# A change to a kernel

A Trainium2 kernel in Tile. Each change is traced through the code before it is run; then its result is given, and at the end why.

## The inputs

From the reference program:

~~~python
D_MODEL = 1024
BATCH = 1
SEQ = 256
DEPTH = 2
N_BRANCH = 4
HEAD_DIM = 64
BRANCH_WIDTH = D_MODEL // N_BRANCH
N_HEADS = BRANCH_WIDTH // HEAD_DIM
NORM_EPS = 1e-6
RW_DECAY_LORA = 64
RW_AAA_LORA = 64
RW_GATE_LORA = 128
RW_DECAY_SCALE = 0.606531
RW_LN_EPS = 64e-5
SB_BLOCK = 128
RET_CHUNK = 128
RET_GN_EPS = 1e-5
ROPE_BASE = 10000.0
CONV_WIDTH = 31
CONV_LN_EPS = 1e-5
D_FF = 2816
N_EXPERTS = 8
TOP_K = 2
D_FF_EXPERT = 1408
MOE_BLOCK = 256
RW_IN = 3 * BRANCH_WIDTH + RW_DECAY_LORA + RW_AAA_LORA + RW_GATE_LORA
SB_IN = 3 * BRANCH_WIDTH
RET_IN = 4 * BRANCH_WIDTH
CONV_IN = 2 * BRANCH_WIDTH
N_IN = RW_IN + SB_IN + RET_IN + CONV_IN
MIX_SPLITS = [RW_IN, RW_IN + SB_IN, RW_IN + SB_IN + RET_IN]
RW_SPLITS = [BRANCH_WIDTH, 2 * BRANCH_WIDTH, 3 * BRANCH_WIDTH,
             3 * BRANCH_WIDTH + RW_DECAY_LORA, 3 * BRANCH_WIDTH + RW_DECAY_LORA + RW_AAA_LORA]
RMS_EPS = 1e-6
ROPE_THETA = 500000.0
SSD_HEAD_DIM = 64
SSD_D_INNER = D_MODEL
SSD_GROUPS = 4
def setup_inputs(seed=0):
    out = dict(first_inputs(seed))
    for name, value in second_inputs(seed + 1).items():
        if name != "x":
            out[name + "_2"] = value
    return out
def setup_inputs(seed=0):
    import zlib
    import numpy as np
    out = dict(_drawn_inputs(seed))
    spreads = {}
    factors = {'rw_k_k': 3.319,
     'rw_ln_b': 8.0,
     'sb_q_norm': 2.706,
     'conv_b': 6.321,
     'conv_ln_b': 8.0,
     'even_conv_b_2': 6.727,
     'even_q_norm_2': 8.0,
     'even_k_norm_2': 8.0,
     'odd_norm_w_2': 6.285,
     'odd_q_norm_2': 8.0,
     'odd_k_norm_2': 8.0}
    for name, (base, spread) in spreads.items():
        noise = np.random.default_rng([zlib.crc32(name.encode()), seed]).standard_normal(out[name].shape)
        drawn = base * np.exp(spread * noise) if base else spread * noise
        out[name] = jnp.asarray(drawn.astype(out[name].dtype))
    for name, factor in factors.items():
        out[name] = (out[name] * factor).astype(out[name].dtype)
    return out
~~~

## The kernel

This version passes the check below. Parts that the changes do not touch are left out, as marked.

~~~python
import math
from contextlib import ExitStack
import numpy as np
import concourse.bacc as bacc
import concourse.bass as bass
import concourse.tile as tile
from concourse import mybir
from concourse.bass_utils import run_bass_kernel_spmd
F32 = mybir.dt.float32
F32R = mybir.dt.float32r
BF16 = mybir.dt.bfloat16
I32 = mybir.dt.int32
AF = mybir.ActivationFunctionType
ALU = mybir.AluOpType
AX = mybir.AxisListType
PSUM = bass.MemoryType.PSUM
T = 256
D = 1024
KT = 8
L = 2
NE = 8
FFT = 22
EFT = 11
NEG = -1.0e30
MR = 3
CONV_LAG = 2000
RW_SCALE = 0.606531
NEWTON = -0.703952253
SS_SCALE = 1.0 / (16.0 * -NEWTON ** 3)
def _const_tables():
# ... lines 31 to 44 left out
        same = i[:, None] // (2 * b) == i[None, :] // (2 * b)
# ... lines 46 to 68 left out
    c2 = {"pcos": tm(np.concatenate([co, co], 1)), "psin": tm(np.concatenate([-si, si], 1))}
    c3 = {"iota": np.broadcast_to(1000.0 + i[None, :], (128, 128)), "riota": np.broadcast_to(8.0 - np.arange(8)[None, :], (128, 8))}
    m = {}
    m["identb"] = np.eye(128)
# ... lines 73 to 105 left out
PE_ = {}
# ... lines 107 to 110 left out
    _n += _w
PE_N = _n
class _WS:
    def __init__(self, K, ap, w, spare=None):
        self.K, self.ap, self.w, self.i, self.spare = K, ap, w, 0, spare or {}
        self.raw, self.parts = [], []
        self.n_raw = self.n_parts = 0
    def ahead(self, n_raw, n_parts):
        K = self.K
        while self.n_raw < max(n_raw, n_parts):
            r = K.rawp.tile([128, 1024], F32, tag="raw", name=K.nm("raw"))
            K.nc.sync.dma_start(r, self.ap[self.n_raw])
            self.raw.append(r)
            self.n_raw += 1
        while self.n_parts < n_parts:
            if self.n_parts in self.spare:
                hi, lo = self.spare[self.n_parts]()
            else:
                hi = K.hlp.tile([128, 1024], F32R, tag="whi", name=K.nm("whi"))
                lo = K.hlp.tile([128, 1024], F32R, tag="wlo", name=K.nm("wlo"))
            K.split(self.raw.pop(0), hi, lo)
            self.parts.append((hi, lo))
            self.n_parts += 1
    def next(self):
        w, per = self.w, 1024 // self.w
        self.ahead(0, self.i // per + 1)
        hi, lo = self.parts[self.i // per]
        o = (self.i % per) * w
        self.i += 1
        return hi[:, o:o + w], lo[:, o:o + w]
def _bc(z, n):
    return z.unsqueeze(1).to_broadcast([z.shape[0], n, z.shape[-1]])
def _bc4(z, n):
    return z.unsqueeze(1).to_broadcast([z.shape[0], n, z.shape[1], z.shape[2]])
class _K:
    def __init__(self, tc, a, ctx, dbg=None):
        self.tc, self.nc, self.a, self.ctx, self.dbg = tc, tc.nc, a, ctx, dbg or {}
        nc = self.nc
        p = lambda name, **k: ctx.enter_context(tc.tile_pool(name=name, **k))
        self.cp = p("cp", bufs=1)
        self.xp = p("xp", bufs=1)
        self.rawp = p("rawp", bufs=4)
        self.hlp = p("hlp", bufs=3)
        self.pmm = p("pmm", bufs=3, space=PSUM)
        self.uid = 0
        self.clock, self.threads = 0.0, []
        self.held = {}
        self.x = self.xp.tile([128, 2, D], F32, name="x")
        self.ss = self.xp.tile([128, 2, 2], F32, name="ss")
        self.rs = self.xp.tile([128, 2, 2], F32, name="rs")
        xv = a["x"].rearrange("(t p) d -> p t d", t=2)
        nc.scalar.preload_act_table_set("exp_and_others")
        self.cst = self.cp.tile([128, C_N], F32, name="cst")
        for t in range(2):
            for q in range(2):
                s = slice(q * 512, q * 512 + 512)
                (nc.sync if q else nc.scalar).dma_start(self.x[:, t, s], xv[:, t, s])
            if t == 0:
                nc.sync.dma_start(self.cst[:, 0:128], a["cst"][:, 0:128])
        self.mb = self.cp.tile([128, M_N], BF16, name="mb")
        for t in range(2):
            for q in range(2):
                self.sumsq(t, q, self.mmt("sq").rearrange("p a b -> p (a b)"))
        self.masks_ready = False
    def ensure_masks(self, pool, tag):
        if not self.masks_ready:
            self.load_masks(self.mb, self.a["msk"], pool, tag)
            self.masks_ready = True
    def load_masks(self, dst, ap, pool, tag):
        n = dst.shape[-1]
        for o in range(0, n, 384):
            w = min(384, n - o)
            mt = pool.tile([128, 384], F32, tag=tag, bufs=2, name=self.nm("mt"))
            self.nc.gpsimd.dma_start(mt[:, :w], ap[:, o:o + w])
            self.nc.gpsimd.tensor_copy(dst[:, o:o + w], mt[:, :w])
    def nm(self, s):
        self.uid += 1
        return f"{s}_{self.uid}"
    def c(self, k):
        o, w = C_OFF[k]
        return self.cst[:, o:o + w]
    def m(self, k):
        o, w = M_OFF[k]
        return self.mb[:, o:o + w]
    def banks(self, ctx, **lanes):
        self.pmx = ctx.enter_context(self.tc.tile_pool(name=self.nm("pmx"), bufs=1, space=PSUM, reuse_waits="tile"))
        self.lanes, self.lane = lanes, "mx"
    def mx(self, name):
        return self.pmx.tile([128, 512], F32, tag=self.lane, bufs=self.lanes[self.lane], name=self.nm(name))
    def mx2(self, name):
        return self.mx(name).rearrange("p (f t) -> p f t", f=2)
    def mmt(self, name):
        return self.pmm.tile([128, 2, 256], F32, tag="mm", name=self.nm(name))
    def dump(self, key, t):
        if key in self.dbg:
            self.nc.gpsimd.dma_start(self.dbg[key], t)
    def split(self, src, hi, lo, scale=None):
        nc = self.nc
        if scale is None:
            return nc.scalar.activation(hi, src, AF.Copy), nc.vector.tensor_sub(lo, src, hi.bitcast(F32))
        else:
            nc.scalar.activation(hi, src, AF.Copy, scale=scale)
            nc.vector.scalar_tensor_tensor(lo, src, scale, hi.bitcast(F32), op0=ALU.mult, op1=ALU.subtract)
    def mm(self, out, lhsT, rhs, **kw):
        n = math.prod(rhs.shape[1:])
        rate = 4 if rhs.dtype == F32 or (rhs.dtype == F32R and n < 256) else 1
        self.clock += max(n, 64) * rate / 2400.0
        return self.nc.tensor.matmul(out, lhsT, rhs, **kw)
    def tr(self, out, z, ident=None):
        self.clock += 128 / 1200.0
        return self.nc.tensor.transpose(out, z, self.c("ident") if ident is None else ident)
    def mm3(self, out, lh, ll, rh, rl, start, stop):
        first = self.mm(out, lh, rh, start=start, stop=False)
        self.mm(out, lh, rl, start=False, stop=False)
        self.mm(out, ll, rh, start=False, stop=stop)
        return first
    def spawn(self, gen, lane="mx", wait=0.0):
        self.threads.append([gen, lane, self.clock + wait])
    def run(self, jobs):
        while True:
            for th in self.threads:
                if th[2] <= self.clock:
# ... lines 233 to 238 left out
                    break
            else:
                self.lane = "mx"
                w = next(jobs, self) if jobs is not None else True
# ... lines 243 to 248 left out
                else:
                    return
    def pool(self, units, k):
        lane, left = self.lane, 0
        def unit(u):
            nonlocal left
            yield from u
            left -= 1
# ... lines 257 to 263 left out
    def until(self, flag):
        while not flag():
            yield 0.3
    def gemm_f(self, ws, h, nk=KT):
        hh, hl = h
        ps = self.mmt("gf")
        for f in range(2):
            for k in range(nk):
                wh, wl = ws.next()
                self.mm3(ps[:, f, :], wh, wl, hh[:, k, :], hl[:, k, :], k == 0, k == nk - 1)
                yield
        return ps
    def gemm_t(self, ws, h, between=None, after=()):
        hh, hl = h
        many = isinstance(ws, list)
# ... lines 279 to 293 left out
    def overtake(self, key, ins):
        later = self.held.pop(key, None)
        if later is not None:
            self.tc.add_manual_dep(later.ins, ins.ins.name, mybir.DependencyInfo(
                mybir.DependencyClass.NoSync, mybir.DependencyReason.DATA), reason="issue order")
    def rsqrt(self, v, y, t):
        nc = self.nc
        yi = y.bitcast(I32)
        nc.vector.tensor_scalar(yi, v.bitcast(I32), -0.5, float(0x5F1FFFF9), op0=ALU.mult, op1=ALU.add)
        for c1, c0 in ((-0.703952253, 0.703952253 * 2.38924456), (-0.5, 1.5)):
            nc.vector.tensor_mul(t, v, y)
            nc.vector.scalar_tensor_tensor(t, t, c1, y, op0=ALU.mult, op1=ALU.mult)
            nc.vector.scalar_tensor_tensor(y, t, c0, y, op0=ALU.add, op1=ALU.mult)
        return y
    def sumsq(self, t, q, junk):
        self.nc.scalar.activation(junk, self.x[:, t, q * 512:q * 512 + 512], AF.Square, scale=SS_SCALE,
                                  accum_out=self.ss[:, t, q:q + 1])
    def inv_rms(self, t):
        nc = self.nc
        v, y, w = self.ss[:, t, 0:1], self.rs[:, t, 0:1], self.rs[:, t, 1:2]
        nc.vector.tensor_scalar(v, v, self.ss[:, t, 1:2], 1e-6 * D * SS_SCALE ** 2, op0=ALU.add, op1=ALU.add)
        nc.vector.tensor_scalar(y.bitcast(I32), v.bitcast(I32), -0.5, float(0x5F1FFFF9), op0=ALU.mult, op1=ALU.add)
        for c in (-2.38924456, -3.0 / NEWTON ** 2):
            nc.vector.tensor_scalar(w, y, v, y, op0=ALU.mult, op1=ALU.mult)
            nc.vector.scalar_tensor_tensor(y, w, c, y, op0=ALU.add, op1=ALU.mult)
        return y
    def norm_tiles(self):
        return tuple(self.xp.tile([128, KT, T], F32R, tag=n, name=self.nm(n)) for n in ("hh", "hl"))
    def gain_row(self, i, tile):
        (self.nc.scalar if i == 0 else self.nc.gpsimd).dma_start(tile, self.a["gains"][i:i + 1, :].to_broadcast([128, D]))
        return tile
    def norm_half(self, t, h, gain, xn):
# ... lines 326 to 342 left out
        return last
    def out_proj(self, ap, h, nk=KT, norm=True, out=None, skew=2, spare=()):
        nc = self.nc
        hh, hl = h
# ... lines 347 to 351 left out
            def products(t, k, w):
                s = slice(t * 128, t * 128 + 128)
                return self.mm3(ps[t], hh[k][:, s], hl[k][:, s], *w, k == 0, k == nk - 1)
            def finish(t):
                self.held["add"] = nc.vector.tensor_add(self.x[:, t, c], self.x[:, t, c], ps[t])
                if out is not None:
                    nc.sync.dma_start(out.rearrange("(t p) d -> p t d", t=2)[:, t, c], self.x[:, t, c])
                elif norm:
                    self.sumsq(t, q, ps[t])
# ... lines 361 to 375 left out
    def mix_layer(self, l):
        nc, tc = self.nc, self.tc
        with ExitStack() as ctx:
            p = lambda name, **k: ctx.enter_context(tc.tile_pool(name=self.nm(name), reuse_waits="tile", **k))
# ... lines 380 to 383 left out
            c1t = bp.tile([128, C1_N], F32, name="c1t")
            lora = bp.tile([128, 768], F32, name="lora")
            grow = self.gain_row(2 * l, gp.tile([128, D], F32, tag="gth", name=self.nm("grow")))
            par = bp.tile([128, P1_N], F32, name="par1")
# ... lines 388 to 395 left out
            hp = bp.tile([128, 96], F32, name="hp")
# ... lines 397 to 410 left out
            xn = gp.tile([128, 2, D], F32, tag="gth", name=self.nm("xn"))
            h = self.norm_tiles()
            brt = lambda tag: lp.tile([128, 2, 2, T], F32R, tag=tag, name=self.nm("br"))
            br, gth = [None] * 4, [None] * 4
            def jobs():
                last = self.norm_half(0, h, grow, xn)
                vret = bp.tile([128, 2, 256], F32, name="vret")
                vsb = bp.tile([128, 2, 256], F32, name="vsb")
                pr, sp = gp.tile([128, 2, D], F32R, tag="gth", name=self.nm("gth")), (lambda: (pr[:, 0], pr[:, 1]))
# ... lines 420 to 424 left out
                rk = lp.tile([128, 4, T], F32, tag="C", name="rk")
                vpg = bp.tile([128, 4, T], F32, name="vpg")
# ... lines 427 to 436 left out
                up = bp.tile([128, 2, T + 30], F32, name="up")
                nc.gpsimd.memset(up[:, :, 0:30], 0.0)
                ps = yield from self.gemm_f(wf, h)
                ua = lp.tile([128, 2, 256], F32, tag="E", name="ua")
                nc.scalar.activation(ua, ps, AF.Copy)
                ps = yield from self.gemm_f(wf, h)
                th = self.tp.tile([128, 2, 256], F32, tag="w0", name=self.nm("th"))
                nc.scalar.activation(th, ps, AF.Tanh, scale=0.5)
                nc.vector.scalar_tensor_tensor(up[:, :, 30:], th, 1.0, ua, op0=ALU.add, op1=ALU.mult)
                cy = self.conv(up, lp.tile([128, 2, T], F32, tag="E", name="cy"), dwh, g("cb"))
                wt = _WS(self, wi[20:24], 256)
                qk = lp.tile([128, 2, 2, 256], F32, tag="A", name="sbqk")
# ... lines 449 to 453 left out
                rq = lp.tile([128, 2, 2, 256], F32, tag="B", name="rq")
# ... lines 455 to 457 left out
                gs = bp.tile([128, 2, 256], F32, name="gs")
                th = self.tp.tile([128, 2, 256], F32, tag="w0", name=self.nm("th"))
# ... lines 460 to 463 left out
                for i in (3, 2, 1):
                    gth[i] = gp.tile([128, 2, D], F32, tag="gth", name=self.nm("gth")).rearrange(
# ... lines 466 to 471 left out
            def others(qk, vsb, vret, cy):
                yield from self.sbreak(l, qk, vsb, qg8, g("kg"), brt, br)
                yield from self.until(lambda: ret)
                yield from self.retention(l, ret[0][0], vret, ret[0][1], gnh, brt, br)
                yield from self.conv_norm(l, cy, clwh, clbh, brt, br)
            def merge():
                ws = _WS(self, self.a[f"w_merge_{l}"], 128)
                mg, mh, ml = gth[3], [], []
                for fp in range(4):
                    s = slice(2 * fp, 2 * fp + 2)
                    o = mg[:, s, :]
                    for i in (3, 2, 1, 0):
                        if i:
                            gt = gth[i][:, s, :]
                        else:
                            gt = self.tp.tile([128, 2, T], F32, tag=("hs", "hc")[fp % 2], name=self.nm("g0"))
# ... lines 488 to 493 left out
                    m = self.rp.tile([128, 2, 2, T], F32R, tag=("MB", "Tn", "Tt", "AR")[fp], name=self.nm("m"))
# ... lines 495 to 498 left out
                pair = lambda *t: lambda: [lp.tile([128, D], F32R, tag=n, name=self.nm("wx")) for n in t]
# ... lines 500 to 502 left out
    def headnorm(self, ps, n, pool, eps):
        nc = self.nc
        t2 = lambda tag, shape: pool.tile(shape, F32, tag=tag, name=self.nm(tag))
        H = [128, n, 64]
        ps = ps.rearrange("p (h e) -> p h e", e=64)
        bch = lambda z: z.unsqueeze(2).to_broadcast(H)
        m, v, y, t = (t2(k, [128, n]) for k in ("hm", "hv", "hy", "ht"))
        nc.vector.reduce_sum(m, ps, axis=AX.X)
# ... lines 511 to 520 left out
    def rwkv(self, l, rk, vpg, lora, g, a0h, kah, kac, brt, br):
        nc, rp = self.nc, self.rp
        mm = self.mm
# ... lines 524 to 526 left out
        t5 = lambda tag, shape: rp.tile(shape, F32, tag=tag, name=self.nm(tag))
        FT = [128, 2, T]
        CH = [128, 2, 2, 128]
# ... lines 530 to 536 left out
        ps = self.mx2("lw")
        for c in range(2):
            mm(ps[:, c, :], tw[:, c * 128:(c + 1) * 128], w2, start=True, stop=True)
        nc.scalar.activation(sg, ps, AF.Tanh, scale=0.5)
# ... lines 541 to 555 left out
        ps = self.mx2("aa")
# ... lines 557 to 560 left out
        ps = self.mx2("vt")
# ... lines 562 to 581 left out
        AR = t5("AR", [128, 2, 2, 2, 128])
# ... lines 583 to 587 left out
        MB = t5("MB", [128, 2, 4, 128])
# ... lines 589 to 613 left out
        ps = self.mx2("bon")
# ... lines 615 to 619 left out
        BK = t5("BK", [128, 2, 256])
        ps = self.mx2("bk")
# ... lines 622 to 626 left out
        W = t5("WG", [128, 2, 4, 64])
# ... lines 628 to 667 left out
        for c in range(2):
            G = t5("WG", [128, 4, 3, 128])
# ... lines 670 to 715 left out
            def turn(c, yn):
                ps = self.mx2("yT")
                for f in range(2):
                    self.tr(ps[:, f, 0:128], yn[:, f * 128:f * 128 + 128])
                    nc.scalar.activation(y[:, f, c * 128:c * 128 + 128], ps[:, f, 0:128], AF.Identity,
                                         scale=g("lnw")[:, f:f + 1], bias=g("lnb")[:, f:f + 1])
            def later(c, yn):
                turn(c, yn)
                yield 0.0
# ... lines 725 to 737 left out
    def sbreak(self, l, qk, vsb, qg8, kg, brt, br):
        nc, mm = self.nc, self.mm
        t5 = lambda tag, shape, **k: self.tp.tile(shape, F32, tag=tag, name=self.nm(tag), **k)
# ... lines 741 to 793 left out
    def retention(self, l, rq, vret, gs, gnh, brt, br):
        nc, mm = self.nc, self.mm
        t5 = lambda tag, shape, **k: self.tp.tile(shape, F32, tag=tag, name=self.nm(tag), **k)
# ... lines 797 to 809 left out
        def values(h, e):
            hs = slice(h * 64, h * 64 + 64)
            mm(o[:, 0, hs], e[:, 0:128], vret[:, 0, hs], start=h == 0, stop=True, **kw)
            mm(o[:, 1, hs], e[:, 128:256], vret[:, 0, hs], start=False, stop=False, **kw)
            mm(o[:, 1, hs], e[:, 256:384], vret[:, 1, hs], start=False, stop=True, **kw)
# ... lines 815 to 828 left out
        ps = self.mx2("rT")
# ... lines 830 to 837 left out
    def conv(self, up, y, dwh, cb):
        nc = self.nc
        for f in range(2):
            nc.gpsimd.tensor_scalar(y[:, f, :], up[:, f, 0:T], dwh[:, f * 31:f * 31 + 1], cb[:, f:f + 1],
                                    op0=ALU.mult, op1=ALU.add)
        with self.tc.high_priority(-CONV_LAG):
            for j in range(1, 31):
                for f in range(2):
                    nc.vector.scalar_tensor_tensor(y[:, f, :], up[:, f, j:j + T], dwh[:, f * 31 + j:f * 31 + j + 1], y[:, f, :],
                                                   op0=ALU.mult, op1=ALU.add)
        return y
    def conv_norm(self, l, y, clwh, clbh, brt, br):
        nc = self.nc
        t5 = lambda tag, shape, **k: self.tp.tile(shape, F32, tag=tag, name=self.nm(tag), **k)
        ps = self.mx2("cT")
        for t in range(2):
            for f in range(2):
                self.tr(ps[:, t, f * 128:f * 128 + 128], y[:, f, t * 128:t * 128 + 128])
        m, v, ry, rt = (t5(n, [128, 2]) for n in ("cm", "cv", "cr", "ct"))
        yn = t5("hc", [128, 2, 256])
        for t in range(2):
# ... lines 859 to 863 left out
        nc.vector.tensor_scalar(v, v, 1.0 / 256.0, 1e-5, op0=ALU.mult, op1=ALU.add)
        rs = self.rsqrt(v, ry, rt)
        for t in range(2):
            nc.vector.tensor_scalar(yn[:, t, :], ps[:, t, :], m[:, t:t + 1], rs[:, t:t + 1], op0=ALU.add, op1=ALU.mult)
        yield 3.5
        ps = self.mx2("cT2")
# ... lines 870 to 881 left out
    def ffn_layer(self, l):
        nc, tc = self.nc, self.tc
        with ExitStack() as ctx:
            p = lambda name, **k: ctx.enter_context(tc.tile_pool(name=self.nm(name), reuse_waits="tile", **k))
            self.banks(ctx, mx=5)
            fp, pad, lp, tp = p("fp", bufs=1), p("pad", bufs=1), p("lp", bufs=1), p("ft", bufs=2)
            gain = self.gain_row(2 * l + 1, fp.tile([128, D], F32, name="grow"))
            xn = fp.tile([128, 2, D], F32, name="xn")
            h = self.norm_tiles()
            pad.tile([128, 24 * 256], F32, name="pad")
            uh = lp.tile([128, FFT, T], F32R, name="uh")
            ul = lp.tile([128, FFT, T], F32R, name="ul")
            pair = lambda pool=fp: [pool.tile([128, D], F32R, tag="wx", bufs=4, name=self.nm("wx")) for n in range(2)]
            late = lambda: pair(lp)
            def jobs():
                last = self.norm_half(0, h, gain, xn)
                w13 = self.a["ffn_w13"]
                first = []
                for ps in (yield from self.gemm_t([_WS(self, w13[2 * i:2 * i + 2], 256, {1 - i: pair}) for i in range(2)], h,
                                                  lambda: self.norm_half(1, h, gain, xn), last)):
                    t = tp.tile([128, 2, 128], F32, tag="t", name=self.nm("t"))
                    nc.scalar.activation(t, ps[:, :, 0:128], AF.Silu)
                    nc.vector.tensor_mul(t, t, ps[:, :, 128:256])
                    first.append(t)
                ws = _WS(self, w13[4:], 128)
                for j in range(2, FFT):
                    ps = yield from self.gemm_f(ws, h)
                    if j == 2:
                        for i, t in enumerate(first):
                            pt = self.mx("ut")
                            for q in range(2):
                                self.tr(pt[:, q * 128:q * 128 + 128], t[:, q, :])
                            self.split(pt[:, 0:T], uh[:, i, :], ul[:, i, :])
                    t = tp.tile([128, T], F32, tag="t", name=self.nm("t"))
                    nc.scalar.activation(t, ps[:, 0, :], AF.Silu)
                    nc.vector.tensor_mul(t, t, ps[:, 1, :])
                    self.split(t, uh[:, j, :], ul[:, j, :])
                k = lambda z: [z[:, j, :] for j in range(FFT)]
                yield from self.out_proj(self.a["ffn_w2"], (k(uh), k(ul)), FFT, spare=(late, late))
            self.run(jobs())
    def moe_layer(self, l):
        nc, tc = self.nc, self.tc
        mm = self.mm
        with ExitStack() as ctx:
            p = lambda name, **k: ctx.enter_context(tc.tile_pool(name=self.nm(name), reuse_waits="tile", **k))
            self.banks(ctx, mx=5)
            mp = p("mp", bufs=1)
            self.ep, self.e2, self.lp = (p(n, bufs=1) for n in ("me", "me2", "lp"))
            t5 = lambda name, shape, dt=F32: mp.tile(shape, dt, name=self.nm(name))
            rt = t5("rt", [128, KT, NE])
            nc.gpsimd.dma_start(rt, self.a["router"].rearrange("p (k e) -> p k e", k=KT))
            io = t5("io", [128, C3_N])
            nc.gpsimd.dma_start(io, self.a["cst3"])
            riota = io[:, 128:136]
            self.ensure_masks(self.e2, "scr")
            grow = t5("grow", [128, D])
            self.gain_row(2 * l + 1, grow)
            full = self.ep.tile([128, KT, T], F32, tag="pa", name="hfull")
            hn = self.ep.tile([128, 2, D], F32, tag="Xh", bufs=2, name="hn")
            hth = self.xp.tile([128, 2, D], F32R, tag="hh", name=self.nm("hth"))
            htl = self.xp.tile([128, 2, D], F32R, tag="hl", name=self.nm("htl"))
            msk, posx, gw = t5("msk", [128, 2, NE], BF16), t5("posx", [128, 2, NE]), t5("gw", [128, 2, NE])
            def route(t, lg):
                c1 = lambda n: t5(n, [128, 1])
                cand, l2 = t5("cand", [128, NE]), t5("l2", [128, NE])
                ms, ohs = [], []
                for r in range(2):
                    m, best, oh = c1("m"), c1("best"), t5("oh", [128, NE])
                    nc.vector.reduce_max(m, lg, axis=AX.X)
                    nc.vector.scalar_tensor_tensor(cand, lg, m, riota, op0=ALU.is_equal, op1=ALU.mult)
                    nc.vector.reduce_max(best, cand, axis=AX.X)
                    nc.vector.tensor_scalar(oh, cand, best, None, op0=ALU.is_equal)
                    if r == 0:
                        nc.vector.scalar_tensor_tensor(l2, oh, NEG, lg, op0=ALU.mult, op1=ALU.add)
                        lg = l2
                    ms.append(m)
                    ohs.append(oh)
                nc.vector.tensor_add(msk[:, t, :], ohs[0], ohs[1])
                e2, g1, g2 = c1("e2"), c1("g1"), c1("g2")
                nc.scalar.activation(e2, ms[0], AF.Exp, scale=-1.0, bias=ms[1])
                nc.vector.tensor_scalar(g1, e2, 1.0, None, op0=ALU.add)
                nc.vector.reciprocal(g1, g1)
                nc.vector.tensor_mul(g2, e2, g1)
                nc.vector.tensor_scalar(gw[:, t, :], ohs[0], g1, None, op0=ALU.mult)
                nc.vector.scalar_tensor_tensor(gw[:, t, :], ohs[1], g2, gw[:, t, :], op0=ALU.mult, op1=ALU.add)
            for t in range(2):
                rs = self.inv_rms(t)
                lg = self.mx("lg")[:, 0:NE]
                for q in range(2):
                    c = slice(q * 512, q * 512 + 512)
# ... lines 972 to 979 left out
                        self.overtake(("mm", q), ti)
                    s = slice(t * 128, t * 128 + 128)
                    fi = nc.scalar.activation(full[:, 4 * q:4 * q + 4, s], ps, AF.Copy)
                    for k in range(4 * q, 4 * q + 4):
                        mm(lg, full[:, k, s], rt[:, k, :], start=k == 0, stop=k == KT - 1)
                route(t, lg)
            with tc.issue_after(fi.ins), tc.issue_after(xi.ins):
                for t in range(2):
                    self.split(hn[:, t], hth[:, t], htl[:, t])
            ps = self.mx("pos")
            mm(ps[:, 0:8], self.m("strict"), msk[:, 0, :], start=True, stop=True)
# ... lines 991 to 993 left out
            mm(ps[:, 16:24], self.m("onesb"), msk[:, 1, :], start=False, stop=True)
            nc.vector.scalar_tensor_tensor(posx, msk, 1000.0, ps[:, 0:16].rearrange("p (t e) -> p t e", t=2),
                                           op0=ALU.mult, op1=ALU.add)
            cmx, cmi = t5("cmx", [1, 1]), t5("cmi", [1, 1], I32)
            nc.vector.reduce_max(cmx, ps[0:1, 16:24], axis=AX.X)
            nc.vector.tensor_copy(cmi, cmx)
            _, (rv,) = nc.values_load_multi_w_load_instructions(cmi[0:1, 0:1], min_val=0, max_val=T,
                                                               skip_runtime_bounds_check_because="a count of at most 256 tokens")
            iota = io[:, 0:128]
            io2 = t5("io2", [128, 128])
            nc.vector.tensor_scalar(io2, iota, 128.0, None, op0=ALU.add)
            streams = lambda: (_WS(self, self.a[n], w) for n, w in (("moe_w13", 256), ("moe_w2", 512)))
            most = self.moe_pass(hth, htl, iota, posx, gw, *streams(), "", True)
            next(most)
            with tc.If(rv > 128):
                for _ in self.moe_pass(hth, htl, io2, posx, gw, *streams(), "o"):
                    pass
            for _ in most:
                pass
    def moe_pass(self, hth, htl, iota, posx, gw, w13, w2, own, norm=False):
        nc = self.nc
        mm = self.mm
        t5 = lambda tag, shape, dt=F32, pool=self.lp, **k: pool.tile(shape, dt, tag=tag, name=self.nm(tag), **k)
        P = t5(own + "pa", [128, 2, NE, 128], F32R, self.ep if norm else self.lp)
        PT = t5(own + "PT", [128, NE, T], F32R)
        gsl = t5(own + "gsl", [128, NE])
        X = {}
        def prepare(e):
            for e in (e, e + 1):
                ps = self.mx("pt")[:, 0:T]
                for t in range(2):
                    nc.vector.tensor_scalar(P[:, t, e, :], iota, posx[:, t, e:e + 1], None, op0=ALU.is_equal)
                    pw = t5("pw", [128, 128], bufs=4)
                    nc.vector.tensor_scalar(pw, iota, posx[:, t, e:e + 1], gw[:, t, e:e + 1], op0=ALU.is_equal, op1=ALU.mult)
                    self.tr(ps[:, t * 128:(t + 1) * 128], pw)
                scr = t5("scr", [128, T], F32, self.e2, bufs=2)
                nc.scalar.activation(scr, ps, AF.Copy, accum_out=gsl[:, e:e + 1])
                nc.vector.tensor_scalar(PT[:, e, :], ps, 0.0, None, op0=ALU.is_gt)
            e -= 1
            X[e // 2] = [t5(own + n, [128, KT, 256], F32R, q if norm else self.lp, bufs=2 if norm else 1)
                         for n, q in (("Xh", self.ep), ("Xl", self.e2))]
            for k in range(0, KT, 2):
                for src, dst in zip((hth, htl), X[e // 2]):
                    ps = self.mx2("xg")
                    for j in range(2):
                        for t in range(2):
                            mm(ps[:, j, :], src[:, t, (k + j) * 128:(k + j + 1) * 128],
                               P[:, t, e:e + 2, :].rearrange("p e j -> p (e j)"), start=t == 0, stop=t == 1)
                    nc.scalar.activation(dst[:, k:k + 2, :], ps, AF.Copy)
        def scatter(e, ys):
            for t in range(2):
                for q in range(2):
                    c = slice(q * 512, q * 512 + 512)
                    ps = self.mx("sc")
                    for n in range(2):
                        pt = PT[:, e + n, t * 128:t * 128 + 128]
                        mm(ps, pt, ys[n][0][:, c], start=n == 0, stop=False)
                        mm(ps, pt, ys[n][1][:, c], start=False, stop=n == 1)
                    add = nc.vector.tensor_add(self.x[:, t, c], self.x[:, t, c], ps)
                    if norm and e == NE - 2:
                        self.held["add"] = add
                    if norm and e == NE - 2:
                        self.sumsq(t, q, ps)
        prepare(0)
        yield
        ys, todo = [], None
        for e in range(NE):
            Xh, Xl = X[e // 2]
            es = slice((e % 2) * 128, (e % 2) * 128 + 128)
            uh = t5("uh", [128, EFT, 128], F32R, bufs=2)
            ul = t5("ul", [128, EFT, 128], F32R, bufs=2)
            def turn(u, j0, n):
                pt = self.mx("ut").rearrange("p (j t) -> p j t", j=4)
                for j in range(n):
                    self.tr(pt[:, j, :], u[:, j, :])
                self.split(pt[:, :n], uh[:, j0:j0 + n, :], ul[:, j0:j0 + n, :])
            late = None
            for j0 in range(0, EFT, 2):
                n = min(2, EFT - j0)
                ps = self.mmt("eg")
                for j in range(n):
                    for k in range(KT):
                        wh, wl = w13.next()
                        self.mm3(ps[:, j, :], Xh[:, k, es], Xl[:, k, es], wh, wl, k == 0, k == KT - 1)
                u = t5("u", [128, 2, 128], bufs=2)
                nc.scalar.activation(u[:, :n], ps[:, :n, 0:128], AF.Silu)
                nc.vector.tensor_mul(u[:, :n], u[:, :n], ps[:, :n, 128:256])
                if late:
                    turn(*late)
                late = (u, j0, n)
                if j0 == 0 and todo:
                    scatter(*todo)
                    todo = None
                if j0 == 4 and e % 2 and e + 1 < NE:
                    prepare(e + 1)
            yp = [self.mx("ye") for _ in range(2)]
            for k in range(EFT):
                if k == EFT - 4:
# ... lines 1092 to 1106 left out
    def qk_tables(self, bp, g, names, c2):
        nc = self.nc
        pc = c2[:, 0:32].rearrange("p (t e) -> p t e", t=2)
        ps = c2[:, 32:64].rearrange("p (t e) -> p t e", t=2)
        out = []
        for n in names:
            tb = bp.tile([128, 2, 2, 16], F32, name=self.nm("rtab"))
# ... lines 1114 to 1119 left out
    def qk_norm(self, ps, tab, tp):
        nc = self.nc
        pc, psn, gain = tab
        t5 = lambda tag, shape, **k: tp.tile(shape, F32, tag=tag, name=self.nm(tag), **k)
# ... lines 1124 to 1141 left out
    def qk_turn(self, z, dst):
        q, (_, _, gain) = z
        pt = self.mx2("qkT")
        for f in range(2):
            for t in range(2):
                self.tr(pt[:, f, t * 128:(t + 1) * 128], q[:, 4 * t + 2 * f:4 * t + 2 * f + 2, :])
        self.nc.scalar.activation(dst, pt, AF.Identity, scale=gain)
    def block2_pools(self, ctx):
        nc, tc = self.nc, self.tc
        p = lambda name, **k: ctx.enter_context(tc.tile_pool(name=self.nm(name), reuse_waits="tile", **k))
        bp, lp, tp = (p(n, bufs=1) for n in ("b2", "lp", "t2"))
        par = bp.tile([128, PE_N], F32, name="par2")
        nc.gpsimd.dma_start(par, self.a["par2"])
        c2 = bp.tile([128, C2_N], F32, name="c2")
        nc.gpsimd.dma_start(c2, self.a["cst2"])
        g = lambda k: par[:, PE_[k][0]:PE_[k][0] + PE_[k][1]]
        return bp, lp, tp, g, c2
    def even_layer(self):
        nc = self.nc
        mm = self.mm
        with ExitStack() as ctx:
            self.banks(ctx, mx=5)
            bp, lp, tp, g, c2 = self.block2_pools(ctx)
            t5 = lambda name, shape, dt=F32, **k: bp.tile(shape, dt, name=self.nm(name), **k)
            t6 = lambda tag, shape, **k: tp.tile(shape, F32, tag=tag, name=self.nm(tag), **k)
# ... lines 1167 to 1188 left out
            mixh, mixl = (lp.tile([128, 12, T], F32R, name=self.nm(n)) for n in ("mixh", "mixl"))
# ... lines 1190 to 1214 left out
            def turn(q):
                xst = st["xst"]
                for t in range(2):
                    ps = self.mx("xst")
                    for k in range(4):
                        self.tr(ps[:, k * 128:(k + 1) * 128], xs[:, 4 * q + k, t * 128:(t + 1) * 128])
                    nc.vector.tensor_mul(xst[:, t, q * 512:q * 512 + 512].rearrange("p (h e) -> p h e", e=64),
                                         ps.rearrange("p (h e) -> p h e", e=64),
                                         dtk[:, t, 8 * q:8 * q + 8].unsqueeze(2).to_broadcast([128, 8, 64]))
                    yield 0.2
# ... lines 1225 to 1234 left out
                    def values(hd, e):
                        j = hd % 4
                        s, f, hs = slice(64 * (j % 2), 64 * (j % 2) + 64), j // 2, slice(hd * 64, hd * 64 + 64)
                        mm(yp[s, f, :], xst[:, 0, hs], e[:, 0:256], start=True, stop=False)
                        mm(yp[s, f, 128:256], xst[:, 1, hs], e[:, 256:384], start=False, stop=True)
# ... lines 1240 to 1284 left out
            def later(z, dst, wait):
                yield wait
                self.qk_turn(z, dst)
            def jobs():
                last = self.norm_half(0, h, grow, xn)
                ws = _WS(self, we[0:1], 128)
                def heads(hf):
                    qT, kT, V = (lp.tile([128, 6, T] if n != "v" else [128, 2, 3, 256], F32, tag=n, bufs=2, name=self.nm(n))
# ... lines 1293 to 1308 left out
                def steps0():
                    ps = self.mmt("dt")[:, 0, :]
                    for k in range(KT):
                        wh, wl = ws.next()
                        self.mm3(ps, wh, wl, h[0][:, k, :], h[1][:, k, :], k == 0, k == KT - 1)
                        yield
                    nc.vector.tensor_scalar(dtT, ps[0:16, :], g("dtb")[0:16, :], None, op0=ALU.add)
                    nc.vector.tensor_scalar(zc, dtT, 40.0, None, op0=ALU.min)
                    nc.vector.tensor_sub(dtT, dtT, zc)
                    self.spawn(steps())
# ... lines 1319 to 1347 left out
                def final():
                    yield from self.until(lambda: "dil0" in st)
                    yield from scan()
                    yield from self.dilated(1, *qkv1, nd, gs, mixh, mixl, t6, st)
# ... lines 1352 to 1359 left out
            pair = lambda: [lp.tile([128, D], F32R, tag=n, bufs=2, name=self.nm("wx")) for n in "qk"]
# ... lines 1361 to 1377 left out
    def dilated(self, hf, qT, kT, V, nd, gs, mixh, mixl, t6, st):
        nc, mm = self.nc, self.mm
# ... lines 1380 to 1382 left out
        def unit(sl, q):
# ... lines 1384 to 1387 left out
            for b in range(q + 1):
                S = self.mx("s")
# ... lines 1390 to 1395 left out
            P = t6("P", [128, 768], bufs=2)[:, 0:384 * (q + 1)]
            self.softmax_parts(banks, 384, t6("mx", [128, 2], bufs=2), t6("den", [128, 2], bufs=2), P)
            yield 2.2 + 1.0 * q
            PT = t6("PT", [128, 768], bufs=2)[:, 0:384 * (q + 1)]
# ... lines 1400 to 1409 left out
        yield from self.pool([unit(sl, q) for sl in range(4) for q in range(2)], 2)
# ... lines 1411 to 1415 left out
    def odd_layer(self, out=None):
        nc, mm = self.nc, self.mm
        with ExitStack() as ctx:
            self.banks(ctx, mx=5)
            bp, lp, tp, g, c2 = self.block2_pools(ctx)
            t5 = lambda name, shape, dt=F32, **k: bp.tile(shape, dt, name=self.nm(name), **k)
            t6 = lambda tag, shape, **k: tp.tile(shape, F32, tag=tag, name=self.nm(tag), **k)
# ... lines 1423 to 1429 left out
            t5 = lambda name, shape, dt=F32, **k: lp.tile(shape, dt, name=self.nm(name), **k)
# ... lines 1431 to 1434 left out
            def attention(n, qT, kT, V):
                yield from self.until(lambda: n == 0 or n - 1 in st)
                op = self.mx2("mo")
                def unit(hd):
                    s, f = slice(64 * (hd % 2), 64 * (hd % 2) + 64), hd // 2
                    hs = slice(hd * 64, hd * 64 + 64)
                    S = self.mx("ms")
# ... lines 1442 to 1445 left out
                    P = t6("P", [128, 384], bufs=3)
# ... lines 1447 to 1454 left out
                    PT = t6("PT", [128, 384], bufs=3)
# ... lines 1456 to 1465 left out
            def later(z, dst, wait):
                yield wait
                self.qk_turn(z, dst)
            k = lambda z, a, b: [z[:, j, :] for j in range(a, b)]
            def jobs():
                last = self.norm_half(0, h, grow, xn)
                for n in range(4):
# ... lines 1473 to 1479 left out
                    V = t5("V", [128, 2, 256], bufs=2, tag="v")
# ... lines 1481 to 1496 left out
    def store(self, out):
        self.nc.sync.dma_start(out.rearrange("(t p) d -> p t d", t=2), self.x)
def _fm(v):
    return np.ascontiguousarray(np.asarray(v).reshape(-1, 128).T)
def _blocks(w, n, order="f"):
    k, c = w.shape
    b = w.reshape(k // 128, 128, c // n, n)
    b = b.transpose(1, 2, 0, 3) if order == "f" else b.transpose(1, 0, 2, 3)
    return np.ascontiguousarray(b.reshape(128, -1, min(1024, b[0].size)).transpose(1, 0, 2))
# ... lines 1506 to 1524 left out
        lo = np.zeros((128, 768), np.float32)
# ... lines 1526 to 1568 left out
NAMES = (
# ... lines 1570 to 1574 left out
def _body(K, out):
    K.mix_layer(0)
    K.ffn_layer(0)
    K.mix_layer(1)
    K.moe_layer(1)
    K.even_layer()
    K.odd_layer(out)
def kernel(**inputs):
    f = _pack({n: np.asarray(inputs[n]) for n in NAMES})
    nc = bacc.Bacc("TRN2", target_bir_lowering=False, num_devices=1)
    a = {n: nc.dram_tensor(f"in_{n}", v.shape, mybir.dt.from_np(v.dtype), kind="ExternalInput").ap() for n, v in f.items()}
    out = nc.dram_tensor("out_x", (T, D), F32, kind="ExternalOutput").ap()
    with tile.TileContext(nc, schedule_with_timeline_sim=True) as tc:
        with ExitStack() as ctx:
            _body(_K(tc, a, ctx), out)
    r = run_bass_kernel_spmd(nc, [{f"in_{n}": v for n, v in f.items()}], core_ids=[0])
    return np.asarray(r.results[0]["out_x"]).reshape(1, T, D)
~~~

## The check

Each version is built for the chip and then run in the instruction-level simulator with its race detector on. The run must end, and the outputs must be finite and agree with the reference within bounds. A version can fail by a data race, a semaphore race, a deadlock, NaN or inf, wrong values, a read of memory that it has not written, or a refusal by the build. The simulator fills memory that was never written with NaN and refuses most reads of bytes that still belong to an earlier tile. Tile gives a tile its slot at its first write; tiles of one tag take their slots in the order in which the code first writes them, while other ready work may be reordered; a deadlock over slots is found when the kernel is built. The race detector takes semaphore waits and drains, with what follows from them, as order. Queue order serves between TensorE's matmuls and transposes, except in the row-tile case below; on another engine it does not order a compute instruction's write after an earlier compute instruction's read, whatever the distance. It also counts as data races, when nothing orders them, two engines on one PSUM bank and 32-partition quadrant, reads included; two matmuls from different row tiles of one tiling mode into one bank and quadrant; and two Pool instructions in which different Q7 cores both read or both write the same 16 partitions, the cores being counted from each operand's start partition. A wait on an engine's compute instruction covers its earlier compute instructions. Most reads of SBUF or PSUM bytes last written under another tensor's name are refused, padding included.

## Change 1, to the kernel above

~~~diff
--- before.py
+++ after.py
@@ -980,8 +980,8 @@
                         self.overtake(("mm", q), ti)
                     s = slice(t * 128, t * 128 + 128)
                     fi = nc.scalar.activation(full[:, 4 * q:4 * q + 4, s], ps, AF.Copy)
-                    for k in range(4 * q, 4 * q + 4):
-                        mm(lg, full[:, k, s], rt[:, k, :], start=k == 0, stop=k == KT - 1)
+                for k in range(KT):
+                    mm(lg, full[:, k, s], rt[:, k, :], start=k == 0, stop=k == KT - 1)
                 route(t, lg)
             with tc.issue_after(fi.ins), tc.issue_after(xi.ins):
                 for t in range(2):
@@ -1011,18 +1011,21 @@
             for _ in most:
                 pass
     def moe_pass(self, hth, htl, iota, posx, gw, w13, w2, own, norm=False):
-        nc = self.nc
+        nc, tc = self.nc, self.tc
         mm = self.mm
         t5 = lambda tag, shape, dt=F32, pool=self.lp, **k: pool.tile(shape, dt, tag=tag, name=self.nm(tag), **k)
         P = t5(own + "pa", [128, 2, NE, 128], F32R, self.ep if norm else self.lp)
         PT = t5(own + "PT", [128, NE, T], F32R)
         gsl = t5(own + "gsl", [128, NE])
         X = {}
-        def prepare(e):
+        def prepare(e, after=None):
             for e in (e, e + 1):
                 ps = self.mx("pt")[:, 0:T]
                 for t in range(2):
-                    nc.vector.tensor_scalar(P[:, t, e, :], iota, posx[:, t, e:e + 1], None, op0=ALU.is_equal)
+                    pi = nc.vector.tensor_scalar(P[:, t, e, :], iota, posx[:, t, e:e + 1], None, op0=ALU.is_equal)
+                    if after:
+                        tc.add_manual_dep(pi.ins, after.ins.name, mybir.DependencyInfo(
+                            mybir.DependencyClass.NoSync, mybir.DependencyReason.DATA), reason="issue order")
                     pw = t5("pw", [128, 128], bufs=4)
                     nc.vector.tensor_scalar(pw, iota, posx[:, t, e:e + 1], gw[:, t, e:e + 1], op0=ALU.is_equal, op1=ALU.mult)
                     self.tr(ps[:, t * 128:(t + 1) * 128], pw)
@@ -1055,6 +1058,8 @@
                     if norm and e == NE - 2:
                         self.sumsq(t, q, ps)
         prepare(0)
+        if norm:
+            w13.ahead(3, 2)
         yield
         ys, todo = [], None
         for e in range(NE):
@@ -1077,7 +1082,7 @@
                         self.mm3(ps[:, j, :], Xh[:, k, es], Xl[:, k, es], wh, wl, k == 0, k == KT - 1)
                 u = t5("u", [128, 2, 128], bufs=2)
                 nc.scalar.activation(u[:, :n], ps[:, :n, 0:128], AF.Silu)
-                nc.vector.tensor_mul(u[:, :n], u[:, :n], ps[:, :n, 128:256])
+                ui = nc.vector.tensor_mul(u[:, :n], u[:, :n], ps[:, :n, 128:256])
                 if late:
                     turn(*late)
                 late = (u, j0, n)
@@ -1085,7 +1090,7 @@
                     scatter(*todo)
                     todo = None
                 if j0 == 4 and e % 2 and e + 1 < NE:
-                    prepare(e + 1)
+                    prepare(e + 1, ui)
             yp = [self.mx("ye") for _ in range(2)]
             for k in range(EFT):
                 if k == EFT - 4:
~~~

### Trace

1. The diff in order.
 - Hunk 1 (`moe_layer`): the eight router matmuls into `lg` move out of the `q` loop and run after both halves. Touched: one `mx` bank, `full`, `rt`.
 - Hunk 2: `moe_pass` binds `tc`. `prepare` gains `after`, names the DVE write `pi`, and adds a NoSync edge from it when `after` is given. Touched: `P`, DVE order.
 - Hunk 3: after `prepare(0)` the `norm` pass calls `w13.ahead(3, 2)`. Touched: `rawp` tag `raw` (4 slots), `hlp` tags `whi` and `wlo` (3 slots each).
 - Hunk 4: the product with the gate is named `ui`.
 - Hunk 5: `prepare(e + 1, ui)`.

2. Hunk 1, values. For t=0, s = 0:128. At q=0 the copy writes `full[:, 0:4, s]`; at q=1 it writes `full[:, 4:8, s]`. The loop `for k in range(KT)` then reads k=0..7, each written by one of the two copies, under the same tile name. For t=1 the slice is 128:256, written by its own copies. `s` is set inside the `q` loop, still bound after it, and does not depend on q. The sums are the same eight products in the same order, k=0 to 7.

3. Hunk 1, PSUM. Question: can the `lg` group lose its written bits? The start flag sits on k=0 and the stop on k=7. By the Trainium skill's PSUM page, a start clears the bits of the whole bank on the written quadrants, so only a start in the same bank would hurt. `lg` is one [128, 512] F32 tile, 2 KiB, a bank to itself. The transposes of a half write another tile. Now no transpose of the same t falls between the `lg` matmuls in the code, so the group is less interleaved than before.

4. Hunk 1, slots. `lg` takes its bank at its first write, which is now after the transposes of q=1. Those `ps` tiles free after their ACT copies, and the copies do not depend on `lg`. With `mx=5`, even if the left-out lines (972 to 979) take `ps` from the same tag, two `ps` and one `lg` per t fit, and nothing waits on a later tile. `route(t, lg)` reads `lg` after k=7. `fi` remains the last copy, so `issue_after` still gets an instruction created earlier. That closes the hunk.

5. Hunk 2, direction of the edge. `overtake(key, ins)` calls `add_manual_dep(later.ins, ins.ins.name, ...)`: the first argument is the held one, which is to go after the second. Here the first is `pi` and the second `after`, so `pi` goes after `ui`. Both are `nc.vector` instructions, so an unsynchronised edge means queue order on one engine, and no data is entrusted to it: `pi` reads `iota` and `posx` and writes `P`, while `ui` reads and writes `u` and reads a PSUM tile.

6. Hunk 2, cycles. `ui` is bound in the body at j0=4 just before `prepare(e + 1, ui)`, for e = 1, 3, 5. At e=1, `ui` needs the j0=4 products of expert 1, which read `X[0]`, made by `prepare(0)`. It needs nothing from `prepare(2)`. At e=5 it needs `X[2]`, made by `prepare(4)`. So `pi` after `ui` follows code order and needs no later event.
 Bank order is also code order: the `pt` tiles are first written by `self.tr` after `pw`, and the preceding `mx` tile is the `ut` of `turn(*late)` at j0=4, which needs `u` of j0=2. The `u` tag has two slots, and j0=4 takes the one freed by j0=0's turn, done in j0=2. No loop appears.

7. Hunk 2, scope. The loop variable `e` is rebound inside `prepare`, but `after` is not. `prepare(0)` passes None. In the overflow pass both `ui` and `pi` lie inside the `If`; in the main pass both lie after it, since the generator is resumed there. No edge crosses the block. `if after:` tests an instruction wrapper; `overtake` uses `.ins` of such a wrapper, and no printed line gives it a false value.

8. Hunk 3, counts. `ahead(3, 2)`: max(3, 2) = 3 raws are loaded, within 4 slots. Then parts 0 and 1 are split: `self.raw.pop(0)` takes raw 0, then raw 1, and raw 2 stays in the list. `n_raw`=3, `n_parts`=2. The first `next()` has i=0, per = 1024 // 256 = 4, so `ahead(0, 1)` does nothing and returns part 0. At i=4 part 1 is returned. At i=8 `ahead(0, 3)` finds n_raw=3, loads nothing, splits raw 2. At i=12, raw 3 is loaded. The index of the DMA is `self.ap[self.n_raw]`, so no raw is skipped or repeated. `w13` of expert 0 has 88 blocks, 22 raws, so three raws exist.

9. Hunk 3, slots across the `If`. The main pass yields with `whi` 0 and 1, `wlo` 0 and 1 and raw 2 live; their readers come after `for _ in self.moe_pass(..., "o")`. Question: can the overflow pass starve? Inside the `If` it has one `whi`, one `wlo` and three `raw` slots.
 Its first `next()` splits one part into the third slot. Four matmul groups read it, then i=4 asks for the next part, whose write waits for those matmuls, all inside the block. The last trip of an expert is i=87, the end of raw 21, so no `w13` part is left half used when `w2` starts. With w=512, per=2, and the two column halves of one k could share one part. On printed lines one slot therefore suffices, because slots come from whichever is free.

10. Correction to step 9: "suffices" rests on printed lines only. The body at `if k == EFT - 4:` and the rest of the down projection (lines 1092 to 1106) are left out. A split of the next part there, ahead of use, would need a second slot and starve. The printed code needs `turn(*late)` for j=10 before the down product at k=10, so a turn there would account for the condition, but the line is not visible.

11. Hunk 3, writers and races. `whi` and `wlo` are written by ACT and DVE before the block and read by TensorE after it, under the names in `parts`; Tile places the waits, as it does for `P`, `hth` and `X[0]`, which also live across the block. When the `If` is not taken, the main parts are untouched. F32R operands on `split` are the same kind as before. No tile is added, so SBUF does not grow.

12. Weighing. Values are unchanged in every hunk, and the new edge runs with code order. The riskiest new access is the pair of `whi`/`wlo` parts held across the `If`, which leaves one slot for the overflow pass; it closes with `self.ahead(0, self.i // per + 1)`, which asks for one part at a time. The forecast is that the version passes; a slot deadlock at build is the leading alternative.

Verdict before the run: it passes the check (chance of passing: 75 in 100).

### Result

The version deadlocked.

~~~text
DeadlockException: Deadlock detected!
Tile raw_1286_8675 (needed by I-8594, BassTileConditionalBlock from kernel.py::1008) is waiting for a slot of tag 'raw' of pool 'rawp' (bufs=4); only 1 of that tag's slots is held (by raw_1257_8584), but this control-flow block can't start until as many are free as its body uses.
If the tiles on a line above must be live at the same time, raise bufs= for their tag or give some of them another tag.
  line 1592, in kernel: with tile.TileContext(nc, schedule_with_timeline_sim=True) as tc:
~~~

## Trying a fix

The message says that the conditional block waits for slots of `raw`: its body asks for all 4, and `raw_1257_8584` holds 1. `w13.ahead(3, 2)` loads three raws and splits two; the third is split only at i=8, after the block in the main pass. So the block waits for a tile whose reader follows it. Steps 9 and 10 counted rotation inside the body, not the block's entry rule. By that rule the two parts held in `whi` and `wlo` are the same slip: the body uses all 3 slots of each, and only 1 is free. A repair must leave no such held tile, one that the body itself does not use, in a tag of which the body uses all slots. The main pass's second `Xh` and `Xl` slots, 8 KiB each, are unused until `prepare(2)`; the overflow pass uses `oXh` and `oXl`.

~~~diff
--- before.py
+++ after.py
@@ -1060,5 +1060,9 @@
         prepare(0)
         if norm:
-            w13.ahead(3, 2)
+            def hold(n, q):
+                z = t5(n, [128, 2, D], F32R, q, bufs=2)
+                return z[:, 0], z[:, 1]
+            w13.spare = {0: lambda: hold("Xh", self.ep), 1: lambda: hold("Xl", self.e2)}
+            w13.ahead(2, 2)
         yield
         ys, todo = [], None
~~~

Both raws are split before the block, and the two parts sit in tags that its body never names, so `raw`, `whi` and `wlo` can all become free. Each new tile is 2 x 1024 floats, the size of its tag, so space does not grow. `hn` frees its `Xh` slot after its splits; the parts are last read at i=7 of expert 0, before `prepare(2)` in expert 1 wants the slots. The remaining risk is another fault hidden behind this one, such as the new edges inside the block. Chance of passing: 85 in 100.

The patched version passed the check.

The run confirms that no slot deadlock remains; the patched version was not run on a chip. The patch cures the fault for the check and gives up the third raw tile's early load. That `whi` and `wlo` alone would deadlock stays untested. The demand for all 4 `raw` slots follows from the message: with only 1 of the 4 held, the block still could not start. That the body never names `Xh` or `Xl` rests in part on lines 1092 to 1106, which are left out; the passing build shows only that the slots suffice.

## Why change 1 failed

The rule comes from the message: a control-flow block starts only when as many slots of a tag are free as its body uses (here for new tiles), so a tile that the body does not use and whose last reader can only run after the block must not take one of them. Before the change `prepare(0)` alone preceded the `yield`, so no tile of either stream was live at the block.

On a chip. The build stops while the instructions are being ordered, so no program exists and nothing reaches a chip.

The trace in hindsight. Step 9 went wrong. It counted the live tiles correctly, then answered its question with "one slot therefore suffices, because slots come from whichever is free". That treats the body like straight-line code that may enter with one slot and recycle it, which was assumed and not checked.

The printed code pointed to the risk: the tiles that `moe_pass` itself holds across the block have separate tags through `own` ("opa", "oXh", "oXl"), while `raw`, `whi` and `wlo` are shared. Step 11 likened the weight parts to `P` and `X[0]` and missed that difference. Step 10 looked for a second live part in the down projection, which does not decide this case. Step 12 repeated the false closing with `self.ahead(0, self.i // per + 1)`, and it weighed only the `whi` and `wlo` parts, not raw 2, the held tile that the message names. The counts in step 8 hold.

To carry over. When a change prefetches tiles before a `tc.If` and reads them after it, list each tag held across the block and check that at entry as many of its slots are free as the body uses. It is not enough that the body could run by reusing the slots that are left.
